# Two-layer transformer trunk with sparse attention and a mixture of experts

A Trainium2 kernel in Tile, and a series of changes to it. Each change is traced through the code, then its result is given.

The kernel carries 256 tokens of width 1024, held in the tile `h` as two blocks of 128 partitions, through an indexed attention layer, a gated feed-forward layer, a second attention layer with a compressed branch and two full branches, and a routed expert layer. Many weights arrive by DMA into the `raw` tiles and are split into high and low parts, so that `mm3` builds each of their products from three matmuls. TensorE works through three PSUM tags, `mm` with four banks, `tp` with two and `y` with two, while ScalarE and VectorE do the softmax work and empty the banks. In the second attention layer the generator `compressed` prepares `pcT` one block ahead and pauses at its `yield` between the softmax and the transposes. Dependencies between tiles, and the release of the slots of each tag, order the engines.

## The inputs

The reference program's inputs, by name, type and shape:

~~~text
x: float32 [1, 256, 1024]
c: float32 [1, 1024]
positions: int32 [1, 256]
attn_gain: float32 [2, 1024]
ffn_gain: float32 [2, 1024]
w_ada: float32 [2, 1024, 6144]
b_ada: float32 [2, 6144]
a_w_in: float32 [1, 1024, 2120]
a_w_out: float32 [1, 1024, 1024]
b_w_q: float32 [1, 1024, 1072]
b_w_out: float32 [1, 1024, 1024]
kv_gain: float32 [1024]
w_kv_ada: float32 [1024, 2048]
b_kv_ada: float32 [2048]
w_kv: float32 [1024, 1536]
cmp_pe_k: float32 [32, 64]
cmp_w1_k: float32 [2048, 256]
cmp_w2_k: float32 [256, 64]
cmp_pe_v: float32 [32, 64]
cmp_w1_v: float32 [2048, 256]
cmp_w2_v: float32 [256, 64]
ffn_w_gate: float32 [1, 1024, 2816]
ffn_w_up: float32 [1, 1024, 2816]
ffn_w_down: float32 [1, 2816, 1024]
moe_w_router: float32 [1, 1024, 8]
moe_w_gate: float32 [1, 8, 1024, 3584]
moe_w_up: float32 [1, 8, 1024, 3584]
moe_w_down: float32 [1, 8, 3584, 1024]
final_gain: float32 [1024]
~~~

## The kernel

This version passes the check below. Parts that the changes do not touch are left out, as marked.

~~~python
from contextlib import ExitStack
import numpy as np
import concourse.bass as bass
import concourse.tile as tile
from concourse import mybir
from concourse.masks import make_identity
from concourse._compat import with_exitstack
F32 = mybir.dt.float32
F32R = mybir.dt.float32r
BF16 = mybir.dt.bfloat16
I32 = mybir.dt.int32
U32 = mybir.dt.uint32
AF = mybir.ActivationFunctionType
ALU = mybir.AluOpType
AX = mybir.AxisListType
PSUM = bass.MemoryType.PSUM
D = 1024
SEQ = 256
NT = 2
NH = 16
NKV = 4
GRP = 4
HD = 64
IDXH = 8
TOPK = 64
NCMP = 15
DFF = 2816
NE = 8
DFFE = 3584
EPS = 1e-6
NEG = -1e30
SENT = -3e38
INV_FREQ = np.array([
# ... lines 34 to 39 left out
def trunk(ctx: ExitStack, tc: tile.TileContext, I, out, dbg=None):
    nc = tc.nc
    V, S, G, T = nc.vector, nc.scalar, nc.gpsimd, nc.tensor
    dbg = dbg or {}
    def dump(name, ap):
        if name in dbg:
            nc.sync.dma_start(dbg[name], ap)
    const = ctx.enter_context(tc.tile_pool(name="const", bufs=1))
    small = ctx.enter_context(tc.tile_pool(name="small", bufs=3))
    psum = ctx.enter_context(tc.tile_pool(name="ps", bufs=1, space=PSUM))
    hlp = ctx.enter_context(tc.tile_pool(name="hl", bufs=4))
    rawp = ctx.enter_context(tc.tile_pool(name="raw", bufs=8))
    xrp = ctx.enter_context(tc.tile_pool(name="xr", bufs=1))
    phA = ctx.enter_context(ExitStack())
    vec = phA.enter_context(tc.tile_pool(name="vec", bufs=1))
    up = phA.enter_context(tc.tile_pool(name="up", bufs=1))
    stAda = ExitStack()
    adap = stAda.enter_context(tc.tile_pool(name="ada", bufs=1))
    once, ring = [], [lambda: rawp.tile([128, 2048], F32, name="raw")]
    def raw_tile():
        if once:
            return once.pop(0)()
        ring.append(ring.pop(0))
        return ring[-1]()
    def ps_mm():
        return psum.tile([128, 512], F32, name="mm", bufs=4)
    def ps_tp():
        return psum.tile([128, 512], F32, name="tp", bufs=2)
    def ps_y():
        return psum.tile([128, 512], F32, name="y", bufs=2)
    ccol = const.tile([128, 8], F32, name="ccol")
    nc.sync.dma_start(ccol, I["c"].rearrange("o (p j) -> (o p) j", j=8))
    cact = const.tile([128, 8], F32, name="cact")
    S.activation(cact, ccol, AF.Silu)
    identF = const.tile([128, 128], F32, name="identF")
    make_identity(nc, identF)
    identB = const.tile([128, 128], BF16, name="identB")
    make_identity(nc, identB)
    onesF = const.tile([128, 128], F32, name="onesF")
    G.memset(onesF, 1.0)
    cz = const.tile([128, 8, 32], F32, name="cz")
    G.memset(cz, 0.0)
    V.tensor_copy(cz[:, :, 0], cact)
    halves = const.tile([128, 2], F32, name="halves")
# ... lines 84 to 86 left out
    h = const.tile([128, NT, D], F32, name="h")
    x_src = I["x"].rearrange("o (t p) d -> p (o t) d", p=128)
    vrow = adap.tile([40, 128], F32, name="vrow")
# ... lines 90 to 92 left out
    brow = adap.tile([112, 128], F32, name="brow")
    nc.scalar.dma_start(brow[0:96], I["b_ada"].rearrange("l (k p) -> (l k) p", p=128))
    nc.scalar.dma_start(brow[96:112], I["b_kv_ada"].rearrange("(k p) -> k p", p=128))
    prow = const.tile([2, 128], I32, name="prow")
    nc.scalar.dma_start(prow, I["positions"].rearrange("o (t p) -> (o t) p", p=128))
    invb = const.tile([128, 32], F32, name="invb")
    inv = I["inv_freq"]
    nc.scalar.dma_start(invb, bass.AP(tensor=inv.tensor, offset=inv.offset, ap=[[0, 128], [1, 32]]))
    cb = const.tile([128, 256], F32, name="cb")
# ... lines 102 to 104 left out
    cbB = const.tile([128, 256], BF16, name="cbB")
# ... lines 106 to 108 left out
    gcol = const.tile([128, 40], F32, name="gcol")
# ... lines 110 to 112 left out
    bcol = const.tile([128, 112], F32, name="bcol")
    V.tensor_copy(bcol, tp[:, 0:112])
    act, wait = [cact], []
    def zero_of(dep):
        zero = small.tile([128, 1], F32, name="hold", bufs=6)
        V.tensor_scalar(zero.bitcast(I32), dep.bitcast(I32), 0, None, op0=ALU.bitwise_and)
        return zero
    def hold(*zeros):
        wait.extend(zeros)
    def hold_ada(dep):
        act[0] = small.tile([128, 8], F32, name="act", bufs=2)
        V.tensor_scalar(act[0], cact, zero_of(dep), None, op0=ALU.add)
    def ada(pool, w, col):
        acc = pool.tile([128, 1024], F32, name="acc", bufs=2)
# ... lines 127 to 137 left out
    def cols(acc, n):
        p = ps_tp()
        for k in range(n // 128):
            T.matmul(p[:, k:k + 1], acc[:, k * 128:(k + 1) * 128], onesF[:, 0:1], start=True, stop=True)
        return p[:, 0:n // 128]
    def as_shift(dst, p, b0):
        V.tensor_tensor(dst, p, b0, op=ALU.add)
    def as_scale(dst, p, b0, g):
        V.scalar_tensor_tensor(dst, p, 1.0, b0, op0=ALU.add, op1=ALU.add)
        V.tensor_tensor(dst, dst, g, op=ALU.mult)
    def to_cols(dst, b0, gain=None):
        def end(acc):
            p = cols(acc, 1024)
            if gain is None:
                as_shift(dst, p, bcol[:, b0:b0 + 8])
            else:
                as_scale(dst, p, bcol[:, b0:b0 + 8], gcol[:, gain:gain + 8])
        return end
    def bias_rows(name, l, col, pool):
        dst = pool.tile([128, D], F32, name=name)
        b = I["b_ada"]
        nc.sync.dma_start(dst, bass.AP(tensor=b.tensor, offset=b.offset + l * 6 * D + col, ap=[[0, 128], [1, D]]))
        return dst
    def to_rows(dst):
        def end(acc):
            for n in range(2):
                c = slice(n * 512, (n + 1) * 512)
                p = ps_tp()
                T.matmul(p, onesF, acc[:, c], start=True, stop=True)
                V.tensor_tensor(dst[:, c], dst[:, c], p, op=ALU.add)
        return end
    ada_jobs = []
    def ada_job(pool, w, col, end):
        def steps():
            for acc in ada(pool, w, col):
                yield
            end(acc)
        ada_jobs.append(steps())
    def fill(n=1):
        while n > 0 and ada_jobs:
            try:
                next(ada_jobs[0])
                n -= 1
            except StopIteration:
                ada_jobs.pop(0)
    def ada_row(pool, w, col, end, bufs):
        wv = w.rearrange("(p j) n -> p j n", j=8)
        for n in range(2):
# ... lines 186 to 193 left out
            row = pool.tile([128, 512], F32, name="srow", bufs=bufs)
            S.copy(row, p)
            end(row, n)
    def row_to_cols(dst, b0, gain=None):
        def end(row, n):
            ns = slice(n * 4, n * 4 + 4)
            b = bcol[:, b0 + n * 4:b0 + n * 4 + 4]
            p = cols(row, 512)
            if gain is None:
                as_shift(dst[:, ns], p, b)
            else:
                as_scale(dst[:, ns], p, b, gcol[:, gain + n * 4:gain + n * 4 + 4])
        return end
    def row_to_rows(dst):
        def end(row, n):
            p = ps_tp()
            T.matmul(p, onesF, row, start=True, stop=True)
            c = slice(n * 512, (n + 1) * 512)
            V.tensor_tensor(dst[:, c], dst[:, c], p, op=ALU.add)
        return end
    def ada_pe(pool, w, col, end, bufs=2):
        ada_jobs.append(ada_row(pool, w, col, end, bufs))
    def drain(left=0):
        while len(ada_jobs) > left:
            fill()
    def column(name):
        return const.tile([128, 8], F32, name=name)
    stats = []
    def new_stats(after=None):
        zero = small.tile([128, 1], F32, name="zero", bufs=2)
        if after is None:
            G.memset(zero, 0.0)
        else:
            V.tensor_scalar(zero.bitcast(I32), after.bitcast(I32), 0, None, op0=ALU.bitwise_and)
        S.activation(zero, zero, AF.Sqrt)
        stats.append((small.tile([128, NT, 2], F32, name="ss", bufs=2), zero))
    def stat(t, n):
        ss, zero = stats[-1]
        junk = small.tile([128, 512], BF16, name="junk", bufs=1)
        S.activation(junk, h[:, t, n * 512:(n + 1) * 512], AF.Square, bias=zero, accum_out=ss[:, t, n:n + 1])
    def rstd(t, rs):
        ss = stats[-1][0]
        V.tensor_tensor(rs, ss[:, t, 0:1], ss[:, t, 1:2], op=ALU.add)
        V.tensor_scalar(rs, rs, 1.0 / D, EPS, op0=ALU.mult, op1=ALU.add)
        S.activation(rs, rs, AF.Sqrt)
        V.reciprocal(rs, rs)
    def rms(n=0, jobs=False):
        xr = xrp.tile([128, 2048], F32, name="xr").rearrange("p (t d) -> p t d", t=NT)
        res = []
        for t in range(NT):
            rs = small.tile([128, 1], F32, name="rs", bufs=4)
# ... lines 245 to 252 left out
    def split(hi, lo, src, zero=None, zhi=None):
        if zhi is None:
            S.copy(hi, src)
        else:
            S.activation(hi, src, AF.Identity, bias=zhi)
        if zero is None:
            V.tensor_tensor(lo, src, hi.bitcast(F32), op=ALU.subtract)
        else:
            V.scalar_tensor_tensor(lo, src, zero, hi.bitcast(F32), op0=ALU.add, op1=ALU.subtract)
    def new_u():
        return up.tile([128, 8, SEQ], F32R, name="uh"), up.tile([128, 8, SEQ], F32R, name="ul")
    def mod_T(xn, Ac, Bc, u=None, kks=range(4)):
        uh, ul = u or new_u()
        for kk in kks:
# ... lines 267 to 271 left out
            for i in range(2):
                k = kk * 2 + i
                pk = p[:, i * 256:(i + 1) * 256]
                u = small.tile([128, SEQ], F32, name="u", bufs=2)
# ... lines 276 to 279 left out
    def stream(src, K, n, fills=0):
        sv = src.rearrange("(k p) n -> p k n", p=128)
        step = min(K, 4 if 256 < n < 512 else 2048 // n)
        for k in range(0, K, step):
            kn = min(step, K - k)
            rv = raw_tile()[:, 0:kn * n].rearrange("p (k n) -> p k n", k=kn)
            nc.sync.dma_start(rv, sv[:, k:k + kn])
            fill(fills)
            yield k, kn, rv
    HLW = 1024
    def split_parts(rv, kk, n):
        step = max(1, HLW // n)
        for k in range(0, kk, step):
            kn = min(step, kk - k)
            wh = hlp.tile([128, HLW], F32R, name="wh")
            wl = hlp.tile([128, HLW], F32R, name="wl")
            whv = wh[:, 0:kn * n].rearrange("p (k n) -> p k n", k=kn)
            wlv = wl[:, 0:kn * n].rearrange("p (k n) -> p k n", k=kn)
            split(whv, wlv, rv[:, k:k + kn], *(wait.pop(0) if wait else ()))
            for i in range(kn):
                yield k + i, whv[:, i], wlv[:, i]
    def parts(src, K, n, fills=0):
        for k0, kk, rv in stream(src, K, n, fills):
            for k, wh, wl in split_parts(rv, kk, n):
                yield k0 + k, wh, wl
    def mm3(dst, xh, xl, wh, wl, start, stop):
        T.matmul(dst, xh, wh, start=start, stop=False)
        T.matmul(dst, xl, wh, start=False, stop=False)
        T.matmul(dst, xh, wl, start=False, stop=stop)
# ... lines 309 to 320 left out
    def rope(ps, t, nh, dst, pool, dup=False, w=512):
        x = ps.rearrange("p (n d) -> p n d", d=HD)
        t1 = pool.tile([128, w], F32, name="t1", bufs=2)[:, 0:nh * HD].rearrange("p (n d) -> p n d", d=HD)
        t2 = pool.tile([128, w], F32, name="t2", bufs=1)[:, 0:nh * HD].rearrange("p (n d) -> p n d", d=HD)
# ... lines 325 to 338 left out
    def transposes(srcs):
        p = ps_tp()
        for i, s in enumerate(srcs):
            T.transpose(p[:, i * 128:(i + 1) * 128], s, identF)
        return p
    def residual(pt_of, gate, t, n):
        c = slice(n * 512, (n + 1) * 512)
        V.tensor_tensor(pt_of, pt_of, gate[:, c], op=ALU.mult)
        V.tensor_tensor(h[:, t, c], h[:, t, c], pt_of, op=ALU.add)
        stat(t, n)
    prowf = const.tile([2, 128], F32, name="prowf")
# ... lines 350 to 352 left out
    pos = const.tile([128, 2], F32, name="pos")
    V.tensor_copy(pos, tp[:, 0:2])
    CC = const.tile([128, NT, HD], F32, name="CC")
    SS = const.tile([128, NT, HD], F32, name="SS")
    MAGIC = 12582912.0
# ... lines 358 to 361 left out
    PI = 3.14159250259399
    ang = const.tile([128, NT, 32], F32, name="ang")
    red = const.tile([128, NT, 32], F32, name="red")
# ... lines 365 to 383 left out
    IDXC = ((1536, 320), (1856, 264))
# ... lines 385 to 387 left out
    for q in range(2):
        p = ps_y()
        for j0 in range(0, 8, 2):
# ... lines 391 to 394 left out
            for i in range(2):
                for j in range(2):
                    g = 64 * i + 32 * j
                    T.matmul(p[g:g + 32, :], cz[:, j0 + j], r[:, i, j], start=(j0 == 0), stop=(j0 == 6),
                             tile_position=(0, g))
            if q == 0 and j0 == 0:
                for t in range(NT):
                    nc.sync.dma_start(h[:, t], x_src[:, t])
# ... lines 403 to 407 left out
        srow = adap.tile([128, 512], F32, name="srow", bufs=2)
        S.copy(srow, p)
        p = ps_tp()[:, 0:8].rearrange("p (k i) -> p k i", i=2)
        for k in range(4):
            T.matmul(p[:, k], srow[:, k * 128:(k + 1) * 128], halves, start=True, stop=True)
        ks = slice(q * 4, q * 4 + 4)
        as_scale(Aa0[:, ks], p[:, :, 0], bcol[:, 8 + q * 4:12 + q * 4], gcol[:, ks])
# ... lines 415 to 426 left out
    ap_ = stA.enter_context(tc.tile_pool(name="attA", bufs=1))
    iqT = ap_.tile([128, 4, SEQ], F32, name="iqT")
    ikT = ap_.tile([128, SEQ], F32, name="ikT")
    qT = ap_.tile([128, 8, SEQ], F32, name="qT")
    vA = ap_.tile([128, NT, 256], F32, name="vA")
    iw = ap_.tile([128, NT, IDXH], F32, name="iw")
    xi = [ap_.tile([128, 584], F32, name="xi", bufs=4) for t in range(NT)]
    for t in range(NT):
        S.copy(xi[t][:, 0:320], pts[0][t][:, 0:320])
        S.copy(xi[t][:, 320:584], pts[1][t][:, 0:264])
    for t in range(NT):
        s = slice(t * 128, (t + 1) * 128)
        riq = ap_.tile([128, 512], F32, name="rq", bufs=3)
        rik = ap_.tile([128, 128], F32, name="rik", bufs=2)
        rope(xi[t][:, 0:576], t, 9, (riq, rik), ap_, w=576)
        V.tensor_scalar(iw[:, t], xi[t][:, 576:584], float(IDXH ** -0.5 * HD ** -0.5), None, op0=ALU.mult)
        p = transposes([riq[:, i * 128:(i + 1) * 128] for i in range(4)])
        S.copy(iqT[:, :, s], p.rearrange("p (i t) -> p i t", i=4))
        p = transposes([rik])
        S.copy(ikT[:, s], p[:, 0:128])
    kT = ap_.tile([128, NKV, SEQ], F32, name="iqT")
    kv = proj(uh, ul, w_in[:, 1024:1536], 512)
    scs = []
    for t in range(NT):
        nk = (t + 1) * 128
        sc = ap_.tile([128, SEQ], F32, name="sc", bufs=2)[:, 0:nk]
        for iq in range(2):
            pp = [ps_mm() for _ in range(2)]
            for j in range(2):
                for i in range(2):
                    hs = slice(i * 64, (i + 1) * 64)
                    T.matmul(pp[i][:, j * 256:j * 256 + nk], iqT[hs, iq * 2 + j, t * 128:(t + 1) * 128], ikT[hs, 0:nk],
                             start=True, stop=True)
            for i in range(2):
                rl = ap_.tile([128, 2, SEQ], F32, name="pe", bufs=2)
                S.activation(rl[:, :, 0:nk], pp[i].rearrange("p (j k) -> p j k", j=2)[:, :, 0:nk], AF.Relu)
                for j in range(2):
                    ih = (iq * 2 + j) * 2 + i
                    V.scalar_tensor_tensor(sc, rl[:, j, 0:nk], iw[:, t, ih:ih + 1],
                                           cb[:, 256 - nk:256] if ih == 0 else sc, op0=ALU.mult, op1=ALU.add)
        scs.append(sc)
    dump("sc1", scs[1])
    for t in range(NT):
        rk = ap_.tile([128, 512], F32, name="rq", bufs=3)
        rope(kv[t][:, 0:256], t, 4, rk, ap_, dup=True, w=576)
        S.copy(vA[:, t], kv[t][:, 256:512])
        p = transposes([rk[:, i * 128:(i + 1) * 128] for i in range(4)])
        S.copy(kT[:, :, t * 128:(t + 1) * 128], p.rearrange("p (i t) -> p i t", i=4))
    selB = [ap_.tile([128, (t + 1) * 128], BF16, name=f"selB{t}") for t in range(NT)]
    for n in range(2):
        pt = proj(uh, ul, w_in[:, n * 512:(n + 1) * 512], 512)
        sc = scs[n]
        m8 = ap_.tile([128, 8], F32, name="m8", bufs=2)
# ... lines 480 to 484 left out
        for t in range(NT):
            rq = ap_.tile([128, 512], F32, name="rq", bufs=3)
            rope(pt[t], t, 8, rq, ap_, w=576)
            p = transposes([rq[:, i * 128:(i + 1) * 128] for i in range(4)])
            S.activation(qT[:, n * 4:(n + 1) * 4, t * 128:(t + 1) * 128], p.rearrange("p (i t) -> p i t", i=4),
                         AF.Copy, scale=0.125)
    def new_o(pool):
        return pool.tile([128, 8, SEQ], F32R, name="uh"), pool.tile([128, 8, SEQ], F32R, name="ul")
# ... lines 493 to 499 left out
    for t in range(NT):
        nk = (t + 1) * 128
        ts = slice(t * 128, (t + 1) * 128)
        for gg in range(2):
            po = ps_y()
            for g in (gg * 2, gg * 2 + 1):
                fill(1)
                pp = [ps_mm()[:, 0:2 * nk].rearrange("p (j k) -> p j k", j=2) for _ in range(2)]
                for j in range(2):
                    for i in range(2):
                        T.matmul(pp[i][:, j], identB, selB[t], start=True, stop=False)
                    for i in range(2):
                        hs = slice(i * 64, (i + 1) * 64)
                        T.matmul(pp[i][:, j], qT[hs, g * 2 + j, ts], kT[hs, g, 0:nk], start=False, stop=True)
                pT = []
                for i in range(2):
                    mx = small.tile([128, 2], F32, name="mx")
                    V.tensor_reduce(mx, pp[i], axis=AX.X, op=ALU.max, negate=True)
                    pe = ap_.tile([128, 2, SEQ], F32, name="pe", bufs=2)
                    sm = small.tile([128, 2], F32, name="sm")
                    for j in range(2):
                        S.activation(pe[:, j, 0:nk], pp[i][:, j], AF.Exp, bias=mx[:, j:j + 1], accum_out=sm[:, j:j + 1])
                    rs = small.tile([128, 2], F32, name="rs2")
                    V.reciprocal(rs, sm)
                    for j in range(2):
                        V.tensor_scalar(pe[:, j, 0:nk], pe[:, j, 0:nk], rs[:, j:j + 1], None, op0=ALU.mult)
                    p = transposes([pe[:, j, kb * 128:(kb + 1) * 128] for kb in range(t + 1) for j in range(2)])
                    pT.append(ap_.tile([128, 584], F32, name="xi", bufs=4))
                    S.copy(pT[i][:, 0:2 * nk], p[:, 0:2 * nk])
                c = (g % 2) * 256
                for kb in range(t + 1):
                    for i in range(2):
                        T.matmul(po[i * 64:(i + 1) * 64, c:c + 256], vA[:, kb, g * 64:(g + 1) * 64],
                                 pT[i][:, kb * 256:(kb + 1) * 256], start=(kb == 0), stop=(kb == t))
            pov = po.rearrange("p (i q) -> p i q", i=4)
            gs = slice(gg * 4, gg * 4 + 4)
            S.copy(oh[:, gs, ts], pov)
            V.tensor_tensor(ol[:, gs, ts], pov, oh[:, gs, ts].bitcast(F32), op=ALU.subtract)
    stA.close()
    drain()
    new_stats(sm[:, 0:1])
# ... lines 541 to 544 left out
    dump("h0", h)
    uh, ul = mod_T(rms(4, True), Af0, Bf0)
    dump("uf0", uh.bitcast(F32))
    def gated(pool, pg, pu, n, sgb=2):
        sg = pool.tile([128, 512], F32, name="sg", bufs=sgb)
        S.activation(sg[:, 0:n], pg[:, 0:n], AF.Silu)
        V.tensor_tensor(sg[:, 0:n], sg[:, 0:n], pu[:, 0:n], op=ALU.mult)
        return sg
    def hidden_T(th, tl, sg, n):
        p = transposes([sg[:, i * 128:(i + 1) * 128] for i in range(n // 128)])
        pv = p[:, 0:n].rearrange("p (i t) -> p i t", t=128)
        kb = n // 128
        S.copy(th[:, 0:kb], pv)
        V.tensor_tensor(tl[:, 0:kb], pv, th[:, 0:kb].bitcast(F32), op=ALU.subtract)
        return th, tl
    stF = ExitStack()
    fp = stF.enter_context(tc.tile_pool(name="ffn", bufs=1))
    main = ring[0]
    once[:] = [main] * 6 + [lambda n=n: fp.tile([128, 2048], F32, name=n) for n in ("ff", "ht0", "ht1")]
    ring[:] = [main] * 8 + [lambda: fp.tile([128, 2048], F32, name="fraw")]
# ... lines 565 to 572 left out
    def ffn_T(block):
        v = fp.tile([128, 2048], F32, name=f"ht{block[0] // 512 % 2}").bitcast(F32R).rearrange(
            "p (t u k c) -> p t u k c", t=NT, u=2, k=4)
        return [hidden_T(v[:, t, 0], v[:, t, 1], block[2][t], block[1]) for t in range(NT)]
    def ffn_down(blocks, ht, last=False):
        c0 = blocks[0][0]
        kb = sum(b[1] for b in blocks) // 128
        if last:
            for t in range(NT):
                V.tensor_tensor(ff[0][:, t], ff[0][:, t], gf, op=ALU.mult)
                V.tensor_tensor(h[:, t], h[:, t], ff[0][:, t], op=ALU.add)
        if not ff:
            ff.append(fp.tile([128, 2048], F32, name="ff").rearrange("p (t d) -> p t d", t=NT))
        for nn in range(2):
            c = slice(nn * 512, (nn + 1) * 512)
            py = [ps_y() for _ in range(NT)]
            held = []
            for k, wh, wl in parts(wd[c0:c0 + kb * 128, nn * 512:(nn + 1) * 512], kb, 512, fills=1):
                held.append((k, wh, wl))
                if last and nn == 1 and kb - 4 <= k < kb - 1:
                    continue
                for t in range(NT):
                    for k_, wh_, wl_ in held:
                        th, tl = ht[k_ // 4][t]
                        mm3(py[t], th[:, k_ % 4], tl[:, k_ % 4], wh_, wl_, k_ == 0, k_ == kb - 1)
                held = []
            for t in range(NT):
                if last:
                    residual(py[t], gf, t, nn)
                elif c0 == 0:
                    S.copy(ff[0][:, t, c], py[t])
                else:
                    V.tensor_tensor(ff[0][:, t, c], ff[0][:, t, c], py[t], op=ALU.add)
    chunks = [(c, min(512, DFF - c)) for c in range(0, DFF, 512)]
    pend, ht = [], []
    for c0, n in chunks:
        pg = proj(uh, ul, wg[:, c0:c0 + n], n, fills=1)
        for b in pend[len(ht):]:
            ht.append(ffn_T(b))
        pu = proj(uh, ul, wu[:, c0:c0 + n], n, fills=1)
        cur = (c0, n, [gated(fp, pg[t], pu[t], n, 6) for t in range(NT)])
# ... lines 614 to 625 left out
    bp = stB.enter_context(tc.tile_pool(name="attB", bufs=1))
    stC = ExitStack()
    cmp_ = stC.enter_context(tc.tile_pool(name="cmpB", bufs=1))
    xn = rms(4)
    kh, kl = mod_T(xn, Akv, Bkv)
    wr = const.tile([128, 8, NE], F32, name="wr")
    nc.sync.dma_start(wr, I["moe_w_router"][0].rearrange("(k p) e -> p k e", p=128))
    wrs = const.tile([128, 8, NE], F32, name="wrs")
# ... lines 634 to 637 left out
    wrb = const.tile([128, NE], F32, name="wrb")
# ... lines 639 to 643 left out
    kT = bp.tile([128, NKV, 2, SEQ], F32, name="kT")
    vB = bp.tile([128, NT, 2, 256], F32, name="vB")
    qT = bp.tile([128, 8, SEQ], F32, name="qT")
    w_kv = I["w_kv"]
    peT = {}
    for sfx in "kv":
        perow = cmp_.tile([16, 128], F32, name="perow", bufs=1)
# ... lines 651 to 653 left out
        peT[sfx] = cmp_.tile([128, 16], F32, name="peT", bufs=2)
        V.tensor_copy(peT[sfx], p[:, 0:16])
    w2k = cmp_.tile([128, 2, 2, HD], F32, name="w2k")
    w2v = cmp_.tile([128, 2, HD], F32, name="w2v")
# ... lines 658 to 660 left out
    KT2 = [cmp_.tile([128, NKV, SEQ], F32, name=f"KT2{i}") for i in range(2)]
    pt = proj(kh, kl, w_kv[:, 0:512], 512, fills=1)
    for t in range(NT):
        rk = bp.tile([128, 512], F32, name="rq", bufs=2)
        rope(pt[t][:, 0:256], t, 4, rk, bp, dup=True)
        rv = bp.tile([128, 512], F32, name="rq", bufs=2)
# ... lines 667 to 676 left out
    for br in range(2):
        pt = proj(kh, kl, w_kv[:, (br + 1) * 512:(br + 2) * 512], 512, fills=1)
        for t in range(NT):
            rk = bp.tile([128, 512], F32, name="rq", bufs=2)
            rope(pt[t][:, 0:256], t, 4, rk, bp, dup=True)
            S.copy(vB[:, t, br], pt[t][:, 256:512])
            p = transposes([rk[:, i * 128:(i + 1) * 128] for i in range(4)])
            S.copy(kT[:, :, br, t * 128:(t + 1) * 128], p.rearrange("p (i t) -> p i t", i=4))
    Xs = []
    for kt, sfx in zip(KT2, "kv"):
        X = cmp_.tile([128, 16, NKV, NCMP], F32, name="X", bufs=2)
        pe_ = peT[sfx]
        for a in range(2):
            src = kt[:, :, 16 * a:16 * a + 240].rearrange("p g (n b u) -> p b g n u", n=15, b=8)
            for b in range(8):
                V.tensor_scalar(X[:, a * 8 + b], src[:, b, :, :, 0], pe_[:, a * 8 + b:a * 8 + b + 1], None, op0=ALU.add)
        Xs.append(X)
    ph = ps_mm()
    w1s = [stream(I["cmp_w1_" + sfx], 16, 256, fills=1) for sfx in "kv"]
# ... lines 696 to 701 left out
    hr = cmp_.tile([128, 256], F32, name="hr", bufs=1)
# ... lines 703 to 707 left out
    for i, hr in enumerate(hid):
# ... lines 709 to 712 left out
        hd = cmp_.tile([128, 2, NKV, 32], F32, name="hid", bufs=2)
        G.memset(hd, 0.0)
        V.tensor_copy(hd[:, :, :, 0:15], p[:, 0:128].rearrange("p (c m) -> p c m", c=2)[:, :, 0:60]
                      .rearrange("p c (g n) -> p c g n", g=4))
        hidT.append(hd)
    p = ps_tp()
    for cbk in range(2):
        T.matmul(p[:, 0:128], w2k[:, cbk].rearrange("p u d -> p (u d)"), hidT[0][:, cbk].rearrange("p g n -> p (g n)"),
                 start=(cbk == 0), stop=(cbk == 1))
    kcT = bp.tile([128, NKV, NCMP], F32, name="kcT")
    V.tensor_copy(kcT, p[:, 0:128].rearrange("p (g n) -> p g n", g=4)[:, :, 0:15])
    dump("kcT", kcT)
    VCP = bp.tile([128, NKV, 2, 128], F32, name="VCP")
    G.memset(VCP, 0.0)
    p = ps_tp()
    for g in range(NKV):
        for cbk in range(2):
            hv = cmp_.tile([128, 4, 32], F32, name="hv", bufs=2)
# ... lines 731 to 733 left out
    for hi in range(4):
        rows = slice(hi * 32, hi * 32 + 32)
        V.tensor_copy(VCP[rows, :, hi // 2, (hi % 2) * 64:(hi % 2 + 1) * 64],
                      p[rows, 0:256].rearrange("p (g d) -> p g d", g=4))
    dump("vcp", VCP.rearrange("p g j m -> p (g j) m"))
    stC.close()
    cp = stB.enter_context(tc.tile_pool(name="cp", bufs=1))
    w_q = I["b_w_q"][0]
    sg = bp.tile([128, NT, NH, 3], F32, name="sgate")
    cbias = cp.tile([128, NT, NCMP], F32, name="cbias")
    valid = cp.tile([128, NT], F32, name="valid")
    G.memset(cbias, 0.0)
    G.memset(valid, 1.0)
    for t in range(NT):
        G.affine_select(cbias[:, t], cbias[:, t], pattern=[[-16, NCMP]], compare_op=ALU.is_ge, fill=NEG,
                        base=t * 128 - 31, channel_multiplier=1)
    G.affine_select(valid[:, 0:1], valid[:, 0:1], pattern=[[0, 1]], compare_op=ALU.is_ge, fill=0.0, base=-31,
                    channel_multiplier=1)
    pcT = cp.tile([128, NKV, SEQ], F32, name="pcT")
    def compressed(gg, t, ps):
        ts = slice(t * 128, (t + 1) * 128)
        rs_ = slice(gg * 4, gg * 4 + 4)
        pp = [ps()[:, 0:60].rearrange("p (r n) -> p r n", r=4) for _ in range(2)]
        for r in range(4):
            pr = gg * 4 + r
            for i in range(2):
                hs = slice(i * 64, (i + 1) * 64)
                T.matmul(pp[i][:, r], qT[hs, pr, ts], kcT[hs, pr // 2], start=True, stop=True)
        s = cp.tile([128, 2, 4, NCMP], F32, name="scmp", bufs=1)
        for i in range(2):
            V.tensor_tensor(s[:, i], pp[i], cbias[:, t, None, :].to_broadcast([128, 4, NCMP]), op=ALU.add)
        sv = s.rearrange("p i r n -> p (i r) n")
        mx = small.tile([128, 8], F32, name="mx16", bufs=2)
        V.tensor_reduce(mx, sv, axis=AX.X, op=ALU.max)
        V.tensor_tensor(sv, sv, mx[:, :, None].to_broadcast([128, 8, NCMP]), op=ALU.subtract)
        S.activation(sv, sv, AF.Exp)
        sm = small.tile([128, 8], F32, name="sm16", bufs=2)
        V.tensor_reduce(sm, sv, axis=AX.X, op=ALU.add)
        rs = small.tile([128, 8], F32, name="rs16", bufs=2)
        V.reciprocal(rs, sm)
        rsv = rs.rearrange("p (i r) -> p i r", i=2)
        V.scalar_tensor_tensor(rsv, rsv, valid[:, t:t + 1],
                               sg[:, t].rearrange("p (r i) b -> p i r b", i=2)[:, :, rs_, 0], op0=ALU.mult, op1=ALU.mult)
        pc = cp.tile([128, 8, 32], F32, name="pc", bufs=1)
        G.memset(pc, 0.0)
        V.tensor_tensor(pc.rearrange("p (r i) n -> p i r n", i=2)[:, :, :, 0:15], s,
                        rsv[:, :, :, None].to_broadcast([128, 2, 4, NCMP]), op=ALU.mult)
        yield
        p = transposes([pc[:, g * 4:(g + 1) * 4].rearrange("p i n -> p (i n)") for g in range(2)])
        S.copy(pcT[:, gg * 2:gg * 2 + 2, ts], p[:, 0:256].rearrange("p (g q) -> p g q", g=2))
    for c0, n, nh in ((768, 304, 4), (0, 512, 8), (512, 256, 4)):
        pt = proj(uh, ul, w_q[:, c0:c0 + n], n, fills=1)
        for t in range(NT):
            if n == 304:
                gx = small.tile([128, 48], F32, name="gx")
# ... lines 789 to 791 left out
            rq = bp.tile([128, 512], F32, name="rq", bufs=2)
            rope(pt[t][:, 0:nh * HD], t, nh, rq[:, 0:nh * HD], bp)
            p = transposes([rq[:, i * 128:(i + 1) * 128] for i in range(nh // 2)])
            S.activation(qT[:, c0 // 128:c0 // 128 + nh // 2, t * 128:(t + 1) * 128],
                         p[:, 0:nh * HD].rearrange("p (i t) -> p i t", t=128), AF.Copy, scale=0.125)
# ... lines 797 to 799 left out
    next(first, None)
    ada_pe(bp, w_ada[1], 5120, row_to_rows(gf1), 1)
    drain()
    oh, ol = new_o(up)
    for gg in range(2):
        for t in range(NT):
            nk = (t + 1) * 128
            kbs = t + 1
            ts = slice(t * 128, (t + 1) * 128)
            po = ps_y()
            cnext = iter(()) if gg and t else compressed(gg or t, 1 - t, ps_mm)
            for g in (gg * 2, gg * 2 + 1):
                next(cnext, None)
                pT = [cp.tile([128, 4, 2, 128], F32, name="pT", bufs=4) for _ in range(2)]
                for j in range(2):
                    pr = g * 2 + j
                    pp = [ps_mm()[:, 0:2 * nk].rearrange("p (b k) -> p b k", b=2) for _ in range(2)]
                    for i in range(2):
                        hs = slice(i * 64, (i + 1) * 64)
                        T.matmul(pp[i], qT[hs, pr, ts], kT[hs, g, :, 0:nk], start=True, stop=False)
                    for i in range(2):
                        T.matmul(pp[i][:, :, nk - 128:nk], identB, cbB[:, None, 128:256].to_broadcast([128, 2, 128]),
                                 start=False, stop=True)
                    for i in range(2):
                        hd = pr * 2 + i
                        mx = small.tile([128, 2], F32, name="mx")
                        V.tensor_reduce(mx, pp[i], axis=AX.X, op=ALU.max, negate=True)
                        pe = bp.tile([128, 512], F32, name=("rq", "t1")[i], bufs=2).rearrange("p (b k) -> p b k", b=2)
                        sm = small.tile([128, 2], F32, name="sm")
                        for b in range(2):
                            S.activation(pe[:, b, 0:nk], pp[i][:, b], AF.Exp, bias=mx[:, b:b + 1], accum_out=sm[:, b:b + 1])
                        rs = small.tile([128, 2], F32, name="rs2")
                        V.reciprocal(rs, sm)
                        V.tensor_tensor(rs, rs, sg[:, t, hd, 1:3], op=ALU.mult)
                        for b in range(2):
                            V.tensor_scalar(pe[:, b, 0:nk], pe[:, b, 0:nk], rs[:, b:b + 1], None, op0=ALU.mult)
                        p = transposes([pe[:, b, kb * 128:(kb + 1) * 128] for b in range(2) for kb in range(kbs)])
                        S.copy(pT[i][:, 0:2 * kbs, j], p[:, 0:2 * nk].rearrange("p (o q) -> p o q", q=128))
                c = (g % 2) * 256
                for b in range(2):
                    for kb in range(kbs):
                        for i in range(2):
                            T.matmul(po[i * 64:(i + 1) * 64, c:c + 256], vB[:, kb, b, g * 64:(g + 1) * 64],
                                     pT[i][:, b * kbs + kb], start=(b + kb == 0), stop=(b == 1 and kb == t))
                        if b + kb == 0:
                            for j in range(2):
                                T.matmul(po[:, c + j * 128:c + j * 128 + 128], VCP[:, g, j], pcT[:, g, ts],
                                         start=False, stop=False)
            pov = po.rearrange("p (i q) -> p i q", i=4)
            gs = slice(gg * 4, gg * 4 + 4)
            S.copy(oh[:, gs, ts], pov)
            V.tensor_tensor(ol[:, gs, ts], pov, oh[:, gs, ts].bitcast(F32), op=ALU.subtract)
    stB.close()
    raw2 = ctx.enter_context(tc.tile_pool(name="raw2", bufs=2, side="right"))
    mq = ctx.enter_context(tc.tile_pool(name="moeq", bufs=1, side="right"))
    latep = ctx.enter_context(tc.tile_pool(name="late", bufs=1, side="right"))
    st3 = ExitStack()
    raw3 = st3.enter_context(tc.tile_pool(name="raw3", bufs=1, side="right"))
    stP = ExitStack()
    pre = stP.enter_context(tc.tile_pool(name="pre", bufs=1, side="right"))
    xh = mq.tile([128, NT, D], F32R, name="xh")
    xl = mq.tile([128, NT, D], F32R, name="xl")
    io = mq.tile([128, 256], F32, name="iota")
    G.iota(io, pattern=[[1, 256]], base=1, channel_multiplier=0, allow_small_or_imprecise_dtypes=True)
    tri = mq.tile([128, 128], F32, name="tri")
    G.memset(tri, 1.0)
    G.affine_select(tri, tri, pattern=[[1, 128]], compare_op=ALU.is_ge, fill=0.0, base=0, channel_multiplier=-1)
    hT = pre.tile([128, 8, SEQ], F32, name="hT")
    rs = mq.tile([128, NT], F32, name="rsr")
    sel = mq.tile([128, NT, NE], F32, name="sel")
    gate = mq.tile([128, NT, NE], F32, name="egate")
    rk = mq.tile([128, NT, NE], F32, name="rk")
    lgp = [ps_y() for _ in range(NT)]
    pick2 = []
    def router(n):
        for t in range(NT):
            for k in range(n * 4, n * 4 + 4):
                T.matmul(lgp[t][:, 0:NE], hT[:, k, t * 128:(t + 1) * 128], wr[:, k], start=(k == 0), stop=(k == 7))
    def turned(t, n):
        ts = slice(t * 128, (t + 1) * 128)
        p = transposes([h[:, t, (n * 4 + i) * 128:(n * 4 + i + 1) * 128] for i in range(4)])
        (V.tensor_copy if t else S.copy)(hT[:, n * 4:n * 4 + 4, ts], p.rearrange("p (i q) -> p i q", i=4))
    def choose(t):
        lg = mq.tile([128, NE], F32, name="lg", bufs=2)
# ... lines 884 to 886 left out
        m8 = small.tile([128, 8], F32, name="m8")
        V.max(m8, lg)
        ix = small.tile([128, 8], U32, name="ix")
        V.max_index(ix, m8, lg)
        ixf = small.tile([128, 2], F32, name="ixf")
        V.tensor_scalar(ixf, ix[:, 0:2], 1.0, None, op0=ALU.add)
        m0 = small.tile([128, NE], F32, name="m0")
        m1_ = small.tile([128, NE], F32, name="m1")
        V.tensor_scalar(m0, io[:, 0:NE], ixf[:, 0:1], None, op0=ALU.is_equal)
        V.tensor_scalar(m1_, io[:, 0:NE], ixf[:, 1:2], None, op0=ALU.is_equal)
        V.tensor_tensor(sel[:, t], m0, m1_, op=ALU.add)
        pick2.append((m8, m0, m1_))
        p = ps_tp()
        T.matmul(p[:, 0:NE], tri, sel[:, t], start=True, stop=(t == 0))
        if t == 1:
            T.matmul(p[:, 0:NE], onesF, sel[:, 0], start=False, stop=True)
        V.tensor_tensor(rk[:, t], p[:, 0:NE], sel[:, t], op=ALU.mult)
    new_stats(sm[:, 0:1])
# ... lines 905 to 916 left out
    def low():
        for t in range(NT):
            r = rs[:, t:t + 1]
            if t == 1:
                r = mq.tile([128, 1], F32, name="rs2")
                V.tensor_scalar(r, rs[:, t:t + 1], zero_of(rk[:, 1, 0:1]), None, op0=ALU.add)
            V.scalar_tensor_tensor(xl[:, t], h[:, t], r, xh[:, t].bitcast(F32), op0=ALU.mult, op1=ALU.subtract)
        hold((first, None), *[(zero_of(xl[:, 1, 0:1]), first)] * 3)
    dump("h2", h)
    phA.close()
    stP.close()
    mp = ctx.enter_context(tc.tile_pool(name="moe", bufs=1))
    main, wide = ring[0], lambda: raw2.tile([128, 2048], F32, name="raw")
    once[:] = [main] * 2 + [lambda: raw3.tile([128, 2048], F32, name="raw")] + [main] * 6 + [wide] * 2 \
        + [lambda: xrp.tile([128, 2048], F32, name="xr"), lambda: latep.tile([128, 2048], F32, name="late")]
    ring[:] = [main] * 8 + [wide] * 2
    def gates(dep):
        zero = zero_of(dep)
        for t, (m8, m0, m1_) in enumerate(pick2):
            w = small.tile([128, 4], F32, name="w4")
            V.scalar_tensor_tensor(w[:, 0:1], m8[:, 1:2], zero, m8[:, 0:1], op0=ALU.add, op1=ALU.subtract)
            S.activation(w[:, 1:2], w[:, 0:1], AF.Exp)
            V.tensor_scalar(w[:, 0:1], w[:, 1:2], 1.0, None, op0=ALU.add)
            V.reciprocal(w[:, 2:3], w[:, 0:1])
            V.tensor_tensor(w[:, 3:4], w[:, 1:2], w[:, 2:3], op=ALU.mult)
            V.tensor_scalar(m0, m0, w[:, 2:3], None, op0=ALU.mult)
            V.scalar_tensor_tensor(gate[:, t], m1_, w[:, 3:4], m0, op0=ALU.mult, op1=ALU.add)
    SLOTS = [128] * 4 + [64] * 4
    ORDER = [0, 4, 1, 5, 2, 6, 3, 7]
    rkS = mq.tile([128, NT, NE], F32, name="rkS")
    gateS = mq.tile([128, NT, NE], F32, name="gateS")
    place, over = {0: 0}, []
    def rank():
# ... lines 950 to 952 left out
        cnt = mp.tile([128, NE], F32, name="cnt", bufs=1)
        V.tensor_copy(cnt, p[:, 0:NE])
        key = mp.tile([128, NE], F32, name="key", bufs=1)
        V.scalar_tensor_tensor(key, cnt, 8.0, io[:, 0:NE], op0=ALU.mult, op1=ALU.subtract)
        V.tensor_scalar(key[:, 0:1], key[:, 0:1], 1e5, None, op0=ALU.add)
        k8 = mp.tile([128, 8], F32, name="k8", bufs=1)
        V.max(k8, key)
        ix = mq.tile([128, 8], U32, name="place")
        V.max_index(ix, k8, key)
        ixf = mp.tile([128, NE], F32, name="ixp", bufs=1)
        V.tensor_scalar(ixf, ix, 1.0, None, op0=ALU.add)
        one = mp.tile([128, NE, NE], F32, name="one", bufs=1)
        V.tensor_tensor(one, io[:, None, 0:NE].to_broadcast([128, NE, NE]),
                        ixf[:, :, None].to_broadcast([128, NE, NE]), op=ALU.is_equal)
        cS = mp.tile([128, NE], F32, name="cS", bufs=1)
        for dst, src in ((cS, cnt), *[(d[:, t], x[:, t]) for d, x in ((rkS, rk), (gateS, gate)) for t in range(NT)]):
            w = mp.tile([128, NE, NE], F32, name="byplace", bufs=2)
            V.tensor_tensor(w, one, src[:, None, :].to_broadcast([128, NE, NE]), op=ALU.mult)
            V.tensor_reduce(dst, w, axis=AX.X, op=ALU.add)
        mx = mp.tile([128, 2], F32, name="cmax", bufs=1)
        V.tensor_reduce(mx, cS.rearrange("p (u r) -> p u r", u=2), axis=AX.X, op=ALU.max)
        V.tensor_scalar(mx[:, 1:2], mx[:, 1:2], 64.0, mx[:, 0:1], op0=ALU.add, op1=ALU.max)
        cint = mq.tile([128, 1], I32, name="cint")
        V.tensor_copy(cint, mx[:, 1:2])
        over.append(cint)
        return ix.bitcast(I32)
    def count():
        return nc.values_load(over[0][0:1, 0:1], min_val=0, max_val=512,
                              skip_runtime_bounds_check_because="counts of 256 tokens")
    def expert_of(r, ix):
        if r not in place:
            place[r] = nc.values_load(ix[0:1, r:r + 1], engines=(mybir.EngineType.SP,), min_val=0, max_val=NE - 1,
                                      skip_runtime_bounds_check_because="an index among 8")
    def weights(w, r):
        e = place[r]
        if isinstance(e, int):
            return I[w][0, e]
        return I[w][0][bass.ds(e, 1)].rearrange("o k n -> (o k) n")
    turn_of = [0, 0]
    def heavy_inputs():
        turn_of[0] += 1
        e = mp.tile([128, 2048], F32, name=f"e{turn_of[0] % 2}")
        return [e[:, j * 1024:(j + 1) * 1024].bitcast(F32R).rearrange("p (k c) -> p k c", k=8) for j in range(2)]
    light_room = []
    def light_part(i):
        if not light_room:
            light_room.append(xrp.tile([128, 2048], F32, name="xr"))
            gfx = light_part(2)
            V.tensor_copy(gfx[0:64], gf1[0:64, 0:512])
            V.tensor_copy(gfx[64:128], gf1[64:128, 512:1024])
        return light_room[0][:, i * 512:(i + 1) * 512]
    def light_inputs():
        turn_of[1] += 1
        return light_part(turn_of[1] % 2).rearrange("p (k c) -> p k c", k=8)
    CHS = [(c, min(1024, DFFE - c)) for c in range(0, DFFE, 1024)]
    hid_pool, late = [], []
    def pick(heavy, light, ranks, bases, got):
        P = mp.tile([128, NT, 256], F32R, name="P", bufs=2)
# ... lines 1011 to 1026 left out
        for kk in range(4):
# ... lines 1028 to 1037 left out
            for i in range(2):
                k = kk * 2 + i
                c, b = Af1[:, k:k + 1], Bf1[:, k:k + 1]
                if heavy is not None:
                    u = small.tile([128, SEQ], F32, name="u", bufs=2)[:, 0:128]
# ... lines 1043 to 1050 left out
    def hidden(r, c0, n, x, between):
# ... lines 1052 to 1072 left out
        if not hid_pool:
            st3.close()
            hid_pool.append(ctx.enter_context(tc.tile_pool(name="hid", bufs=1, side="right")))
        return [gated(hid_pool[0], pg, pu, 512 if SLOTS[r] == 128 else n // 2) for pg, pu in zip(*pgu)]
    def slots(r, P):
        PT = hid_pool[0].tile([128, NT, 128], F32R, name="PT", bufs=2)
# ... lines 1079 to 1085 left out
        gs = small.tile([128, 1], F32, name="gs", bufs=4)
        V.tensor_copy(gs, p[:, 0:1])
        return PT, gs
    def late_room():
        if not late:
            late.append(latep.tile([128, 2048], F32, name="late"))
        return late[0]
    def turned_hidden(r, sg, n):
        if SLOTS[r] == 128:
            return hidden_T(*[hid_pool[0].tile([128, 4, 128], F32R, name=x, bufs=2) for x in ("th", "tl")], sg, 512)
        p = transposes([sg[:, i * 128:(i + 1) * 128] for i in range(n // 256)])
        lh = hid_pool[0].tile([128, 4, 128], F32, name="lh", tag="th", bufs=2)
        S.copy(lh[:, 0:n // 256], p[:, 0:n // 2].rearrange("p (i t) -> p i t", t=128))
        return lh
# ... lines 1100 to 1145 left out
        def finish(r, c0, n):
            if c0 == 0:
                py[r] = [ps_y() for _ in range(SLOTS[r] // 64)]
            down(r, c0, n, ht.pop((r, c0)), py[r])
# ... lines 1150 to 1173 left out
                def turn(i, key=prev, sg=sg):
                    ht.setdefault(key[:2], []).append(turned_hidden(key[0], sg[i], key[2]))
# ... lines 1176 to 1184 left out
    rs = small.tile([128, NT], F32, name="rsf", bufs=1)
# ... lines 1186 to 1202 left out
_INS = ['x', 'c', 'positions', 'attn_gain', 'ffn_gain', 'w_ada', 'b_ada', 'a_w_in', 'a_w_out', 'b_w_q', 'b_w_out',
# ... lines 1204 to 1206 left out
def kernel(**inputs):
# ... lines 1208 to 1211 left out
    for name in _INS + ["inv_freq"]:
        a = INV_FREQ if name == "inv_freq" else np.ascontiguousarray(inputs[name])
        arrays["in_" + name] = a
        aps[name] = nc.dram_tensor("in_" + name, a.shape, mybir.dt.from_np(a.dtype), kind="ExternalInput").ap()
    out = nc.dram_tensor("out_0", (1, SEQ, D), F32, kind="ExternalOutput").ap()
# ... lines 1217 to 1221 left out
~~~

## The check

Each version is built for the chip and then run in the instruction-level simulator with its race detector on. The run must end, and the outputs must be finite and agree with the reference within bounds. A version can fail by a data race (a PSUM bank conflict among them), a semaphore race, a deadlock, NaN or inf, wrong values, a read of memory that it has not written, or a refusal by the build. The simulator fills memory that was never written with NaN and refuses most reads of bytes that still belong to an earlier tile. Tile gives a tile its slot at its first write; tiles of one tag take their slots in the order in which the code first writes them, while other ready work may be reordered; a deadlock over slots is found when the kernel is built.

## Change 1, to the kernel above

~~~diff
--- before.py
+++ after.py
@@ -430,7 +430,7 @@
     qT = ap_.tile([128, 8, SEQ], F32, name="qT")
     vA = ap_.tile([128, NT, 256], F32, name="vA")
     iw = ap_.tile([128, NT, IDXH], F32, name="iw")
-    xi = [ap_.tile([128, 584], F32, name="xi", bufs=4) for t in range(NT)]
+    xi = [ap_.tile([128, 584], F32, name="xi", bufs=2) for t in range(NT)]
     for t in range(NT):
         S.copy(xi[t][:, 0:320], pts[0][t][:, 0:320])
         S.copy(xi[t][:, 320:584], pts[1][t][:, 0:264])
@@ -511,7 +511,6 @@
                     for i in range(2):
                         hs = slice(i * 64, (i + 1) * 64)
                         T.matmul(pp[i][:, j], qT[hs, g * 2 + j, ts], kT[hs, g, 0:nk], start=False, stop=True)
-                pT = []
                 for i in range(2):
                     mx = small.tile([128, 2], F32, name="mx")
                     V.tensor_reduce(mx, pp[i], axis=AX.X, op=ALU.max, negate=True)
@@ -523,14 +522,15 @@
                     V.reciprocal(rs, sm)
                     for j in range(2):
                         V.tensor_scalar(pe[:, j, 0:nk], pe[:, j, 0:nk], rs[:, j:j + 1], None, op0=ALU.mult)
-                    p = transposes([pe[:, j, kb * 128:(kb + 1) * 128] for kb in range(t + 1) for j in range(2)])
-                    pT.append(ap_.tile([128, 584], F32, name="xi", bufs=4))
-                    S.copy(pT[i][:, 0:2 * nk], p[:, 0:2 * nk])
-                c = (g % 2) * 256
-                for kb in range(t + 1):
-                    for i in range(2):
-                        T.matmul(po[i * 64:(i + 1) * 64, c:c + 256], vA[:, kb, g * 64:(g + 1) * 64],
-                                 pT[i][:, kb * 256:(kb + 1) * 256], start=(kb == 0), stop=(kb == t))
+                    p = transposes([pe[:, j, kb * 128:(kb + 1) * 128] for j in range(2) for kb in range(t + 1)])
+                    pT = ap_.tile([128, 512], F32, name="pT", bufs=2)
+                    S.copy(pT[:, 0:2 * nk], p[:, 0:2 * nk])
+                    for j in range(2):
+                        c = ((g % 2) * 2 + j) * 128
+                        for kb in range(t + 1):
+                            o = (j * (t + 1) + kb) * 128
+                            T.matmul(po[i * 64:(i + 1) * 64, c:c + 128], vA[:, kb, g * 64:(g + 1) * 64],
+                                     pT[:, o:o + 128], start=(kb == 0), stop=(kb == t))
             pov = po.rearrange("p (i q) -> p i q", i=4)
             gs = slice(gg * 4, gg * 4 + 4)
             S.copy(oh[:, gs, ts], pov)
@@ -759,7 +759,7 @@
             for i in range(2):
                 hs = slice(i * 64, (i + 1) * 64)
                 T.matmul(pp[i][:, r], qT[hs, pr, ts], kcT[hs, pr // 2], start=True, stop=True)
-        s = cp.tile([128, 2, 4, NCMP], F32, name="scmp", bufs=1)
+        s = cp.tile([128, 2, 4, NCMP], F32, name="scmp", bufs=2)
         for i in range(2):
             V.tensor_tensor(s[:, i], pp[i], cbias[:, t, None, :].to_broadcast([128, 4, NCMP]), op=ALU.add)
         sv = s.rearrange("p i r n -> p (i r) n")
@@ -774,7 +774,7 @@
         rsv = rs.rearrange("p (i r) -> p i r", i=2)
         V.scalar_tensor_tensor(rsv, rsv, valid[:, t:t + 1],
                                sg[:, t].rearrange("p (r i) b -> p i r b", i=2)[:, :, rs_, 0], op0=ALU.mult, op1=ALU.mult)
-        pc = cp.tile([128, 8, 32], F32, name="pc", bufs=1)
+        pc = cp.tile([128, 8, 32], F32, name="pc", bufs=2)
         G.memset(pc, 0.0)
         V.tensor_tensor(pc.rearrange("p (r i) n -> p i r n", i=2)[:, :, :, 0:15], s,
                         rsv[:, :, :, None].to_broadcast([128, 2, 4, NCMP]), op=ALU.mult)
@@ -810,9 +810,9 @@
             cnext = iter(()) if gg and t else compressed(gg or t, 1 - t, ps_mm)
             for g in (gg * 2, gg * 2 + 1):
                 next(cnext, None)
-                pT = [cp.tile([128, 4, 2, 128], F32, name="pT", bufs=4) for _ in range(2)]
                 for j in range(2):
                     pr = g * 2 + j
+                    c = ((g % 2) * 2 + j) * 128
                     pp = [ps_mm()[:, 0:2 * nk].rearrange("p (b k) -> p b k", b=2) for _ in range(2)]
                     for i in range(2):
                         hs = slice(i * 64, (i + 1) * 64)
@@ -824,7 +824,7 @@
                         hd = pr * 2 + i
                         mx = small.tile([128, 2], F32, name="mx")
                         V.tensor_reduce(mx, pp[i], axis=AX.X, op=ALU.max, negate=True)
-                        pe = bp.tile([128, 512], F32, name=("rq", "t1")[i], bufs=2).rearrange("p (b k) -> p b k", b=2)
+                        pe = cp.tile([128, 2, SEQ], F32, name="pe", bufs=3)
                         sm = small.tile([128, 2], F32, name="sm")
                         for b in range(2):
                             S.activation(pe[:, b, 0:nk], pp[i][:, b], AF.Exp, bias=mx[:, b:b + 1], accum_out=sm[:, b:b + 1])
@@ -834,17 +834,13 @@
                         for b in range(2):
                             V.tensor_scalar(pe[:, b, 0:nk], pe[:, b, 0:nk], rs[:, b:b + 1], None, op0=ALU.mult)
                         p = transposes([pe[:, b, kb * 128:(kb + 1) * 128] for b in range(2) for kb in range(kbs)])
-                        S.copy(pT[i][:, 0:2 * kbs, j], p[:, 0:2 * nk].rearrange("p (o q) -> p o q", q=128))
-                c = (g % 2) * 256
-                for b in range(2):
-                    for kb in range(kbs):
-                        for i in range(2):
-                            T.matmul(po[i * 64:(i + 1) * 64, c:c + 256], vB[:, kb, b, g * 64:(g + 1) * 64],
-                                     pT[i][:, b * kbs + kb], start=(b + kb == 0), stop=(b == 1 and kb == t))
-                        if b + kb == 0:
-                            for j in range(2):
-                                T.matmul(po[:, c + j * 128:c + j * 128 + 128], VCP[:, g, j], pcT[:, g, ts],
-                                         start=False, stop=False)
+                        pT = cp.tile([128, 512], F32, name="pT", bufs=3)
+                        S.copy(pT[:, 0:2 * nk], p[:, 0:2 * nk])
+                        for b in range(2):
+                            for kb in range(kbs):
+                                o = (b * kbs + kb) * 128
+                                T.matmul(po[i * 64:(i + 1) * 64, c:c + 128], vB[:, kb, b, g * 64:(g + 1) * 64],
+                                         pT[:, o:o + 128], start=False, stop=(b == 1 and kb == t))
             pov = po.rearrange("p (i q) -> p i q", i=4)
             gs = slice(gg * 4, gg * 4 + 4)
             S.copy(oh[:, gs, ts], pov)
~~~

The change feeds both attention loops from smaller `pT` tiles with 128-column matmuls, resizes `xi`, `scmp` and `pc`, moves the second `pe` to `cp`, and removes the `VCP` matmuls. Two things are to be checked: whether each 128-column group of the first loop's `po` finishes before a `start=True` clears its bits, and whether the second loop's `po` is opened by `start=True` and includes the `VCP` term.

In the first loop each `(i, j)` pair issues its `t + 1` matmuls over `kb` back to back, opened by `start=(kb == 0)`. They write one bank of one tile, so code order is kept. The next `start=True` on those 64 partitions comes after `kb == t`, and it clears written-bits, not data, so a finished group keeps its sum. The two values of `i` lie in different quadrants. This place holds.

In the second loop the only matmuls left on `po` are those with `vB`, all `start=False`. `po` comes from `ps_y`, whose two slots earlier tiles of tag `y` have used. The Trainium skill's PSUM page says that bits stay set until a `first_mm` matmul clears them, and that a matmul without it adds where they are set.

So block `gg = 0`, `t = 0` adds to bytes that still belong to an earlier `y` tile, a read the simulator refuses; a chip would add the stale sum wherever the bits are set. The `VCP` term is missing too, but only the later output comparison would show that.

Verdict: it reads memory that it has not written, or goes out of bounds.

Result: the version read memory that it had not written, or went out of bounds.

~~~text
RuntimeError: Attempt to read data for psum tensor y_4228 (id: 205) accessed memory that's potentially conflicting with
  - y_4190 (line 69, id: 201)
~~~

## Change 2, to the kernel above

~~~diff
--- before.py
+++ after.py
@@ -430,7 +430,7 @@
     qT = ap_.tile([128, 8, SEQ], F32, name="qT")
     vA = ap_.tile([128, NT, 256], F32, name="vA")
     iw = ap_.tile([128, NT, IDXH], F32, name="iw")
-    xi = [ap_.tile([128, 584], F32, name="xi", bufs=4) for t in range(NT)]
+    xi = [ap_.tile([128, 584], F32, name="xi", bufs=2) for t in range(NT)]
     for t in range(NT):
         S.copy(xi[t][:, 0:320], pts[0][t][:, 0:320])
         S.copy(xi[t][:, 320:584], pts[1][t][:, 0:264])
@@ -511,7 +511,6 @@
                     for i in range(2):
                         hs = slice(i * 64, (i + 1) * 64)
                         T.matmul(pp[i][:, j], qT[hs, g * 2 + j, ts], kT[hs, g, 0:nk], start=False, stop=True)
-                pT = []
                 for i in range(2):
                     mx = small.tile([128, 2], F32, name="mx")
                     V.tensor_reduce(mx, pp[i], axis=AX.X, op=ALU.max, negate=True)
@@ -523,14 +522,15 @@
                     V.reciprocal(rs, sm)
                     for j in range(2):
                         V.tensor_scalar(pe[:, j, 0:nk], pe[:, j, 0:nk], rs[:, j:j + 1], None, op0=ALU.mult)
-                    p = transposes([pe[:, j, kb * 128:(kb + 1) * 128] for kb in range(t + 1) for j in range(2)])
-                    pT.append(ap_.tile([128, 584], F32, name="xi", bufs=4))
-                    S.copy(pT[i][:, 0:2 * nk], p[:, 0:2 * nk])
-                c = (g % 2) * 256
-                for kb in range(t + 1):
-                    for i in range(2):
-                        T.matmul(po[i * 64:(i + 1) * 64, c:c + 256], vA[:, kb, g * 64:(g + 1) * 64],
-                                 pT[i][:, kb * 256:(kb + 1) * 256], start=(kb == 0), stop=(kb == t))
+                    p = transposes([pe[:, j, kb * 128:(kb + 1) * 128] for j in range(2) for kb in range(t + 1)])
+                    pT = ap_.tile([128, 512], F32, name="pT", bufs=2)
+                    S.copy(pT[:, 0:2 * nk], p[:, 0:2 * nk])
+                    for j in range(2):
+                        c = ((g % 2) * 2 + j) * 128
+                        for kb in range(t + 1):
+                            o = (j * (t + 1) + kb) * 128
+                            T.matmul(po[i * 64:(i + 1) * 64, c:c + 128], vA[:, kb, g * 64:(g + 1) * 64],
+                                     pT[:, o:o + 128], start=(kb == 0), stop=(kb == t))
             pov = po.rearrange("p (i q) -> p i q", i=4)
             gs = slice(gg * 4, gg * 4 + 4)
             S.copy(oh[:, gs, ts], pov)
@@ -759,7 +759,7 @@
             for i in range(2):
                 hs = slice(i * 64, (i + 1) * 64)
                 T.matmul(pp[i][:, r], qT[hs, pr, ts], kcT[hs, pr // 2], start=True, stop=True)
-        s = cp.tile([128, 2, 4, NCMP], F32, name="scmp", bufs=1)
+        s = cp.tile([128, 2, 4, NCMP], F32, name="scmp", bufs=2)
         for i in range(2):
             V.tensor_tensor(s[:, i], pp[i], cbias[:, t, None, :].to_broadcast([128, 4, NCMP]), op=ALU.add)
         sv = s.rearrange("p i r n -> p (i r) n")
@@ -774,7 +774,7 @@
         rsv = rs.rearrange("p (i r) -> p i r", i=2)
         V.scalar_tensor_tensor(rsv, rsv, valid[:, t:t + 1],
                                sg[:, t].rearrange("p (r i) b -> p i r b", i=2)[:, :, rs_, 0], op0=ALU.mult, op1=ALU.mult)
-        pc = cp.tile([128, 8, 32], F32, name="pc", bufs=1)
+        pc = cp.tile([128, 8, 32], F32, name="pc", bufs=2)
         G.memset(pc, 0.0)
         V.tensor_tensor(pc.rearrange("p (r i) n -> p i r n", i=2)[:, :, :, 0:15], s,
                         rsv[:, :, :, None].to_broadcast([128, 2, 4, NCMP]), op=ALU.mult)
@@ -810,9 +810,9 @@
             cnext = iter(()) if gg and t else compressed(gg or t, 1 - t, ps_mm)
             for g in (gg * 2, gg * 2 + 1):
                 next(cnext, None)
-                pT = [cp.tile([128, 4, 2, 128], F32, name="pT", bufs=4) for _ in range(2)]
                 for j in range(2):
                     pr = g * 2 + j
+                    c = ((g % 2) * 2 + j) * 128
                     pp = [ps_mm()[:, 0:2 * nk].rearrange("p (b k) -> p b k", b=2) for _ in range(2)]
                     for i in range(2):
                         hs = slice(i * 64, (i + 1) * 64)
@@ -820,6 +820,7 @@
                     for i in range(2):
                         T.matmul(pp[i][:, :, nk - 128:nk], identB, cbB[:, None, 128:256].to_broadcast([128, 2, 128]),
                                  start=False, stop=True)
+                    T.matmul(po[:, c:c + 128], VCP[:, g, j], pcT[:, g, ts], start=True, stop=False)
                     for i in range(2):
                         hd = pr * 2 + i
                         mx = small.tile([128, 2], F32, name="mx")
@@ -834,17 +835,13 @@
                         for b in range(2):
                             V.tensor_scalar(pe[:, b, 0:nk], pe[:, b, 0:nk], rs[:, b:b + 1], None, op0=ALU.mult)
                         p = transposes([pe[:, b, kb * 128:(kb + 1) * 128] for b in range(2) for kb in range(kbs)])
-                        S.copy(pT[i][:, 0:2 * kbs, j], p[:, 0:2 * nk].rearrange("p (o q) -> p o q", q=128))
-                c = (g % 2) * 256
-                for b in range(2):
-                    for kb in range(kbs):
-                        for i in range(2):
-                            T.matmul(po[i * 64:(i + 1) * 64, c:c + 256], vB[:, kb, b, g * 64:(g + 1) * 64],
-                                     pT[i][:, b * kbs + kb], start=(b + kb == 0), stop=(b == 1 and kb == t))
-                        if b + kb == 0:
-                            for j in range(2):
-                                T.matmul(po[:, c + j * 128:c + j * 128 + 128], VCP[:, g, j], pcT[:, g, ts],
-                                         start=False, stop=False)
+                        pT = cp.tile([128, 512], F32, name="pT", bufs=3)
+                        S.copy(pT[:, 0:2 * nk], p[:, 0:2 * nk])
+                        for b in range(2):
+                            for kb in range(kbs):
+                                o = (b * kbs + kb) * 128
+                                T.matmul(po[i * 64:(i + 1) * 64, c:c + 128], vB[:, kb, b, g * 64:(g + 1) * 64],
+                                         pT[:, o:o + 128], start=False, stop=(b == 1 and kb == t))
             pov = po.rearrange("p (i q) -> p i q", i=4)
             gs = slice(gg * 4, gg * 4 + 4)
             S.copy(oh[:, gs, ts], pov)
~~~

The change feeds both attention loops from smaller `pT` tiles with 128-column matmuls, resizes `xi`, `scmp` and `pc`, and opens each slice of the second loop's `po` with a `start=True` `VCP` matmul. Two things are to be checked: whether each `po` slice is fully accumulated before another `start=True` clears its bank's bits, and whether the first loop's `pT` offsets match the new transpose order.

For each `g` and `j` of the second loop, `T.matmul(po[:, c:c + 128], VCP[:, g, j], pcT[:, g, ts], start=True, stop=False)` is followed by `2 * kbs` `vB` matmuls for each `i`, on the same 128 columns. That is 5 matmuls per slice at `t = 0` and 9 at `t = 1`. Accesses to one bank of one tile keep code order, and the Trainium skill's TensorE page says that matmuls complete in program order. The next `start=True` clears the whole bank's bits only after the slice is complete, and its data stays. Four openings at `c` of 0, 128, 256 and 384 fill `po`. Each later block's `pcT` is finished before the block begins, as both `next(cnext, None)` calls fall one block earlier, and `next(first, None)` ahead of the loop finishes the first block's.

In the first loop the transposes now run `j` outside and `kb` inside, so block `(j, kb)` lies at `(j * (t + 1) + kb) * 128`, which is `o`. The copy moves `2 * nk` columns, all `2 * (t + 1)` blocks. Each `(i, j)` slice of `po` there also runs its matmuls back to back, from `start=(kb == 0)` to `kb == t`, before the next `start=True`. `xi` then serves only its two original tiles, for which two slots suffice. The two new `pT` buffers of 2048 bytes take less than the two `xi` buffers of 2336 given up, and `cp` shrinks too.

Verdict: it passes the check.

Result: the version passed the check.

## Change 3, on top of change 2

~~~diff
--- before.py
+++ after.py
@@ -759,7 +759,7 @@
             for i in range(2):
                 hs = slice(i * 64, (i + 1) * 64)
                 T.matmul(pp[i][:, r], qT[hs, pr, ts], kcT[hs, pr // 2], start=True, stop=True)
-        s = cp.tile([128, 2, 4, NCMP], F32, name="scmp", bufs=2)
+        s = cp.tile([128, 2, 4, NCMP], F32, name="scmp", bufs=1)
         for i in range(2):
             V.tensor_tensor(s[:, i], pp[i], cbias[:, t, None, :].to_broadcast([128, 4, NCMP]), op=ALU.add)
         sv = s.rearrange("p i r n -> p (i r) n")
@@ -825,7 +825,7 @@
                         hd = pr * 2 + i
                         mx = small.tile([128, 2], F32, name="mx")
                         V.tensor_reduce(mx, pp[i], axis=AX.X, op=ALU.max, negate=True)
-                        pe = bp.tile([128, 512], F32, name=("rq", "t1")[i], bufs=2).rearrange("p (b k) -> p b k", b=2)
+                        pe = cp.tile([128, 2, SEQ], F32, name="pe", bufs=3)
                         sm = small.tile([128, 2], F32, name="sm")
                         for b in range(2):
                             S.activation(pe[:, b, 0:nk], pp[i][:, b], AF.Exp, bias=mx[:, b:b + 1], accum_out=sm[:, b:b + 1])
~~~

The change returns `scmp` to one buffer and takes the second attention loop's `pe` from a three-buffer tag in `cp` instead of the `rq` and `t1` tags of `bp`. Two things are to be checked: whether `cp` with the three `pe` buffers fits in SBUF beside the other open pools, and whether `scmp`'s earlier tile is always released without waiting on work behind the next `compressed` call.

A `pe` buffer is 2 × 256 fp32, 2048 bytes per partition, so three take 6144. The three `pT` buffers take another 6144, two `pc` buffers 2048 and one `scmp` 480: 14816 bytes. In the kernel at the top, the same pool spends 16384 on four `pT` buffers of 4096, 1024 on `pc` and 480 on `scmp`: 17888. The other tiles of `cp` are unchanged, and `bp` keeps `rq` and `t1` for `rope`, so `cp` fits with 3072 bytes to spare.

The last reader of `s` is the `V.tensor_tensor` that writes `pc`, ahead of the `yield`. It needs `pp`, `cbias`, `sg`, `valid` and a `pc` slot. With two `pc` slots it waits for the transposes of the call before the previous one, already issued: `next(first, None)` precedes the loop, and each `cnext` is finished by its block's second `next`. Nothing behind the next call is needed.

Each `pe` is freed by its own `transposes`, and only columns `0:nk`, all written by the `AF.Exp` lines, are read.

Verdict: it passes the check.

Result: the version passed the check.
